# A change to a kernel

A Trainium2 kernel in Tile. Each change is traced through the code before it is run; then its result is given, and at the end why.

## The inputs

From the reference program:

~~~python
D_MODEL = 1024
BATCH = 1
SEQ = 512
DEPTH = 2
GRID_W = 64
CTX_LEN = 256
HEAD_DIM = 64
N_GROUPS = 4
GROUP_W = D_MODEL // N_GROUPS
A_HEADS = GROUP_W // HEAD_DIM
A_KV_HEADS = A_HEADS // 2
A_WINDOW = 128
BLK = 128
CONV_CH = GROUP_W
CONV_K = 31
C_HEADS = GROUP_W // HEAD_DIM
C_QK_DIM = HEAD_DIM // 2
C_V_DIM = HEAD_DIM
D_HEADS = GROUP_W // HEAD_DIM
NA_KH = 8
NA_KW = 16
FFN_HIDDEN = -(-8 * D_MODEL // (3 * 256)) * 256
PROJ_SIZES = (A_HEADS * HEAD_DIM, A_KV_HEADS * HEAD_DIM, A_KV_HEADS * HEAD_DIM,
              2 * CONV_CH,
              C_HEADS * 2 * C_QK_DIM, C_HEADS * 2 * C_QK_DIM, C_HEADS * C_V_DIM,
              D_HEADS * HEAD_DIM, D_HEADS * HEAD_DIM, D_HEADS * HEAD_DIM)
IN_WIDTH = sum(PROJ_SIZES)
SPLIT_IDX = tuple(int(v) for v in np.cumsum(PROJ_SIZES)[:-1])
MIX_WIDTH = A_HEADS * HEAD_DIM + CONV_CH + C_HEADS * C_V_DIM + D_HEADS * HEAD_DIM
ROPE_BASE = 10000.0
EPS = 1e-6
NEG_INF = -1e30
_drawn_inputs = setup_inputs
def setup_inputs(seed: int = 0) -> dict:
    key = jax.random.key(seed)
    ks = jax.random.split(key, 25)
    nrm = lambda k, shape, s: jax.random.normal(k, shape, jnp.float32) * s
    D, F = D_MODEL, FFN_HIDDEN
    return {
        'x': nrm(ks[0], (BATCH, SEQ, D), 1.0),
        'c': nrm(ks[1], (BATCH, D), 1.0),
        'ctx': nrm(ks[2], (BATCH, CTX_LEN, D), 1.0),
        'c_ctx': nrm(ks[3], (D,), 1.0),
        'norm1_g': 1.0 + nrm(ks[4], (DEPTH, D), 0.1),
        'norm2_g': 1.0 + nrm(ks[5], (DEPTH, D), 0.1),
        'w_ada': nrm(ks[6], (DEPTH, D, 6 * D), 0.5 * D ** -0.5),
        'b_ada': nrm(ks[7], (DEPTH, 6 * D), 0.02),
        'w_in': nrm(ks[8], (DEPTH, D, IN_WIDTH), D ** -0.5),
        'w_out': nrm(ks[9], (DEPTH, MIX_WIDTH, D), MIX_WIDTH ** -0.5),
        'attn_sink': nrm(ks[10], (DEPTH, A_HEADS), 1.0),
        'conv_w': nrm(ks[11], (DEPTH, CONV_K, 1, CONV_CH), CONV_K ** -0.5),
        'conv_b': nrm(ks[12], (DEPTH, CONV_CH), 0.02),
        'conv_ln_g': 1.0 + nrm(ks[13], (DEPTH, CONV_CH), 0.1),
        'conv_ln_b': nrm(ks[14], (DEPTH, CONV_CH), 0.02),
        'diff_lq1': nrm(ks[15], (DEPTH, C_QK_DIM), 0.1),
        'diff_lk1': nrm(ks[16], (DEPTH, C_QK_DIM), 0.1),
        'diff_lq2': nrm(ks[17], (DEPTH, C_QK_DIM), 0.1),
        'diff_lk2': nrm(ks[18], (DEPTH, C_QK_DIM), 0.1),
        'diff_subln_g': 1.0 + nrm(ks[19], (DEPTH, C_V_DIM), 0.1),
        'na_rpb': nrm(ks[20], (DEPTH, D_HEADS, 2 * NA_KH - 1, 2 * NA_KW - 1), 0.1),
        'w_gate': nrm(ks[21], (DEPTH, D, F), D ** -0.5),
        'w_up': nrm(ks[22], (DEPTH, D, F), D ** -0.5),
        'w_down': nrm(ks[23], (DEPTH, F, D), F ** -0.5),
        'final_g': 1.0 + nrm(ks[24], (D,), 0.1),
    }
def setup_inputs(seed=0):
    import zlib
    import numpy as np
    out = dict(_drawn_inputs(seed))
    spreads = {}
    factors = {'norm1_g': 2.672,
     'attn_sink': 64.0,
     'conv_b': 8.0,
     'conv_ln_g': 3.744,
     'conv_ln_b': 8.0,
     'diff_lq1': 8.0,
     'diff_lk1': 8.0,
     'diff_lq2': 8.0,
     'diff_lk2': 7.139,
     'diff_subln_g': 3.607,
     'na_rpb': 8.0}
    for name, (base, spread) in spreads.items():
        noise = np.random.default_rng([zlib.crc32(name.encode()), seed]).standard_normal(out[name].shape)
        drawn = base * np.exp(spread * noise) if base else spread * noise
        out[name] = __import__('jax').numpy.asarray(drawn.astype(out[name].dtype))
    for name, factor in factors.items():
        out[name] = (out[name] * factor).astype(out[name].dtype)
    return out
~~~

## The kernel

This version passes the check below. Parts that the changes do not touch are left out, as marked.

~~~python
import contextlib
import math
import numpy as np
import concourse.bass as bass
import concourse.tile as tile
from concourse import mybir
F32 = mybir.dt.float32
F32R = mybir.dt.float32r
AF = mybir.ActivationFunctionType
ALU = mybir.AluOpType
AX = mybir.AxisListType
PSUM = bass.MemoryType.PSUM
DRAM = bass.MemoryType.DRAM
P = 128
D = 1024
NK = D // P
SEQ = 512
CTX = 256
NT = SEQ + CTX
DEPTH = 2
# ... lines 21 to 24 left out
BIG = 1e30
# ... lines 26 to 35 left out
HPW = PADC + SEQ + PADC + CTX + PADC
ACW = SEQ + PADC + CTX
# ... lines 38 to 41 left out
class Hybrid:
# ... lines 43 to 56 left out
        else:
            kw["side"] = side
        return self.tc.alloc_tile_pool(**kw)
    def tl(self, pool, shape, tag, bufs=1, dt=F32):
        self.n += 1
        return pool.tile(list(shape), dt, tag=tag, name=f"{tag}_{self.n}", bufs=bufs)
    PSUM_TAGS = {
        "flat": {"ada": (512, 2), "ps": (1024, 3)},
        "t": {"pt": (512, 2)},
# ... lines 66 to 71 stand in the diff
        w, n, pool = self.ptags[tag]
        return self.tl(pool, [P, w], tag, n)
    def psum_push(self, mode):
        pool = self.pool("psum", space=PSUM)
        self.pstack.append(pool)
        for tag, (w, n) in self.PSUM_TAGS[mode].items():
            self.ptags[tag] = (w, n, pool)
    def psum_pop(self):
        self.pstack.pop().release()
    def dma(self, out, in_):
        self.nc.sync.dma_start(out, in_)
    def ps2(self, tag):
        w = self.ptags[tag][0] // 2
        a = self.ps(tag)
        return [a[:, 0:w], a[:, w:2 * w]]
    def burst_of(self, todo):
        for n, f in enumerate(todo):
# ... lines 89 to 95 left out
    def bcast(self, ap1d, n):
        return bass.AP(ap1d.tensor, ap1d.offset, ap=[[0, P], [1, n]])
    def pow_m05(self, out, in_, w):
        self.nc.gpsimd.tensor_tensor(out, in_, self.mhalf[:, 0:w], op=ALU.pow)
    def load_raw(self, src):
        raw = self.tl(self.wst, [P, 1024], "wraw", 3)
        self.dma(raw.rearrange("p (k f) -> p k f", f=src.shape[-1]) if len(src.shape) == 3 else raw, src)
# ... lines 103 to 105 left out
    def split_tiles(self, pool=None, tag="w", bufs=3):
        pool = pool or self.wst
        hi = self.tl(pool, [P, 1024], tag + "hi", bufs, F32R)
        lo = self.tl(pool, [P, 1024], tag + "lo", bufs, F32R)
        return hi, lo
    def split(self, hi, lo, src, scale=None, pool=False):
        nc = self.nc
        if scale is None:
            nc.scalar.copy(hi, src)
            eng = nc.gpsimd if pool else nc.vector
            eng.tensor_tensor(lo, src, f32(hi), op=ALU.subtract)
        else:
            nc.scalar.activation(hi, src, AF.Copy, scale=scale)
            nc.vector.scalar_tensor_tensor(lo, src, scale, f32(hi), op0=ALU.mult, op1=ALU.subtract)
    def ahead(self, w, c0):
        self.pre[w.tensor.name, w.offset, c0] = self.w_unit(w, c0)
    def w_unit(self, w, c0, pool=False):
        got = self.pre.pop((w.tensor.name, w.offset, c0), None)
# ... lines 124 to 126 left out
        hi, lo = self.split_tiles()
        self.split(hi, lo, raw, None, pool)
        k8 = lambda a: a.rearrange("p (k f) -> p k f", f=P)
        return k8(hi), k8(lo)
    def w_mixed(self, w, c0):
        raws = [self.load_raw(self.w_cols(w, c0)), self.load_raw(self.w_cols(w, c0 + P))]
        k8 = lambda a: a.rearrange("p (k f) -> p k f", f=P)
        for part in range(2):
            hi, lo = self.split_tiles()
            for g in range(2):
                o = lambda a: k8(a)[:, :, g * 64:g * 64 + 64]
                self.split(o(hi), o(lo), k8(raws[g])[:, :, part * 64:part * 64 + 64])
            yield k8(hi), k8(lo)
    def mm3(self, out, st, mv, first, last):
        mm = self.nc.tensor.matmul
        mm(out, st[0], mv[0], start=first, stop=False)
        mm(out, st[0], mv[1], start=False, stop=False)
        mm(out, st[1], mv[0], start=False, stop=last)
    def setup(self):
# ... lines 146 to 152 left out
        self.drp = self.pool("dram", space=DRAM)
        self.lay = [{} for _ in range(DEPTH)]
# ... lines 155 to 157 left out
        self.psum_push("t")
        self.psum_push("x")
        self.ada_tag = "pt"
        tp = self.tp = self.pool("x", "left")
        crow = self.tl(tp, [16, P], "crow")
        self.dma(crow[0:8, :], t["c"].rearrange("o (k p) -> (o k) p", p=P))
        self.dma(crow[8:16, :], t["c_ctx"].rearrange("(k p) -> k p", p=P))
        self.ident = self.tl(self.cpool, [P, P], "ident")
        self.dma(self.ident, t["eye"])
# ... lines 167 to 170 left out
        self.cstat = self.tl(self.cpool, [P, NK, 32], "cstat")
        nc.vector.memset(self.cstat, 0.0)
        ct = self.tl(tp, [16, P], "ctanh")
        nc.scalar.activation(ct, crow, AF.Tanh, scale=0.5)
        nc.vector.scalar_tensor_tensor(ct, ct, 1.0, crow, op0=ALU.add, op1=ALU.mult)
        pt = self.ps("pt")
        nc.tensor.transpose(pt[:, 0:16], ct, self.ident[:16, :16])
        for v in range(2):
# ... lines 179 to 184 stand in the diff
        pt = self.ps("pt")
        nc.tensor.transpose(pt[:, 0:32], rows, self.ident[:32, :32])
        self.gcol = self.tl(self.cpool, [P, 32], "gcol")
        nc.vector.tensor_copy(self.gcol, pt[:, 0:32])
    def setup_late(self, pool):
        nc, t = self.nc, self.t
        scr = self.tl(pool, [P, NT], "PT", 4)
        self.cs = self.tl(self.cpool, [P, C_END], "cst")
        self.dma(self.cs, t["cst"])
        self.perm = self.tl(self.cpool, [P, 256], "perm")
        self.dma(self.perm, t["perm"])
        rows = scr[0:16, 0:P]
        nc.vector.memset(rows, 0.0)
        for i, g in enumerate(("conv_b", "conv_ln_g", "conv_ln_b")):
            self.dma(rows[4 * i:4 * i + 4, :], t[g].rearrange("l (k p) -> (l k) p", p=P))
        for i in range(2):
            self.dma(rows[12:14, i * 64:i * 64 + 64], t["diff_subln_g"])
        pt = self.ps("pt")
# ... lines 203 to 206 left out
        self.dma(wrow, t["conv_w"].rearrange("l k o (c p) -> (l k o c) p", p=P))
        pt = self.ps("pt")
# ... lines 209 to 214 left out
        for i, g in enumerate(("diff_lq1", "diff_lq2", "diff_lk1", "diff_lk2")):
            self.dma(lv[:, i].rearrange("p l c -> p (l c)"), self.bcast(t[g].rearrange("l c -> (l c)"), DEPTH * 32))
        pr = scr[:, 4 * P:5 * P].rearrange("p (a l c) -> p a l c", a=2, l=DEPTH)
        nc.vector.tensor_tensor(pr, lv[:, 0:2], lv[:, 2:4], op=ALU.mult)
        ls = self.tl(self.cpool, [P, 2, DEPTH], "ls")
        nc.vector.tensor_reduce(ls, pr, axis=AX.X, op=ALU.add)
# ... lines 221 to 224 left out
        self.dma(sk, self.bcast(t["attn_sink"].rearrange("l h -> (l h)"), 4 * DEPTH))
# ... lines 226 to 236 left out
        self.dma(z[:, 32:63], t["na_rpb"].rearrange("l h a b -> (l h a) b"))
        self.rpd = self.tl(self.drp, [120, RPW], "rpd")
# ... lines 239 to 252 left out
        self.dma(b4, bass.AP(src.tensor, src.offset, ap=[[P, 4], [0, 32], [1, P]]))
# ... lines 254 to 257 left out
        ps = self.ps(self.ada_tag)
# ... lines 259 to 280 left out
        pt = self.ps(self.ada_tag)
# ... lines 282 to 342 left out
    def norm_pair(self, l, i, xns, pr, H, pool, tag=None, tmps=None):
# ... lines 344 to 350 left out
    def unit(self, w, H, nctx, order=None, split_lat=False):
        lat = self.ps("pu")
        ctx = self.ps("pu")[:, 0:256] if nctx else None
# ... lines 354 to 364 left out
        for o, c0, c1 in groups:
            for k in range(NK):
                st = (w[0][:, k, :], w[1][:, k, :])
                if c0 == CTX0:
                    mv = [H[i][k // 4][:, k % 4, c0:c1] for i in range(2)]
                else:
                    mv = [hk(k, i, c0, c1) for i in range(2)]
                self.mm3(o, st, mv, k == 0, k == NK - 1)
        return lat, ctx
    def abreast(self, ws, outs, H, groups, by_k):
# ... lines 375 to 377 left out
        for k, n, g in todo:
            x, c0, c1 = groups[g]
# ... lines 380 to 384 left out
        outs, two = [], self.ps2("sc")
# ... lines 386 to 390 left out
                outs.append((self.ps("pu"), self.ps("pu")[:, 0:256] if nctx else None))
# ... lines 392 to 408 left out
        sw = self.ps("pt")
# ... lines 410 to 412 left out
    QKB = 12
    def qk_unit(self, u, H, ctx, scale, pool, rope=None, order=None):
        hi, lo = (self.tl(pool, [P, NT], "qk", self.QKB, F32R) for _ in range(2))
        lat, cx = self.unit(u, H, ctx, order)
# ... lines 417 to 421 left out
    def v_turned(self, u, pool, dst):
        lat, ctx = u
# ... lines 424 to 428 left out
    def split2(self, hi, lo, u, scale=None):
        lat, ctx = u
# ... lines 431 to 452 left out
    def v_units(self, w, c0, H, out, pool=False):
        ws = []
        for i in range(2):
            raw = self.load_raw(w.rearrange("(k p) f -> p k f", p=P)[:, 4 * i:4 * i + 4, c0:c0 + 256])
            hi, lo = self.split_tiles()
# ... lines 458 to 465 left out
            ps = self.ps("pu")
# ... lines 467 to 478 left out
        for nm, c0, sc, cx in (("q", CQ, QSC_C, l == 0), ("k", CK, None, True)):
# ... lines 480 to 487 left out
    def proj_b(self, l, H, pool, u):
        nc, t = self.nc, self.t
        w = t["w_in"][l]
        cx = l == 0
# ... lines 492 to 499 left out
        for a0, a1, _, i in parts:
# ... lines 501 to 512 left out
        for nm, c0, sc in (("q", DQ, QSC_AD), ("k", DK, None)):
# ... lines 514 to 525 left out
    def pv(self, parts, dest):
        nc = self.nc
        po = self.ps(self.pv_tag)
        n = len(parts[0])
        self.burst_of([lambda i=i, j=j: nc.tensor.matmul(po[64 * j:64 * j + 64, 0:P], *parts[j][i], start=(i == n - 1),
                                                         stop=(i == 0)) for i in reversed(range(n)) for j in range(2)])
        src = po[:, 0:P]
        if len(dest.shape) == 3:
            src = src.rearrange("p (r c) -> p r c", r=dest.shape[1])
        nc.scalar.copy(dest, src)
    def mm_rows(self, outs, qs, ks, rows):
        return [lambda o=o, q=q[a][r], k=k[b][r], i=i: self.nc.tensor.matmul(o, q, k, start=(i == 0), stop=(i == 2))
                for i, (a, b) in enumerate(((0, 0), (0, 1), (1, 0))) for o, q, k, r in zip(outs, qs, ks, rows)]
    def blk(self, PT, i):
        return PT[:, i * P:(i + 1) * P]
    def c_attn(self, l, u):
# ... lines 542 to 546 left out
        Q, K = self.qkc["q", u], self.qkc["k", u]
        for n in range(6 if l == 0 else 4):
            lat = n < 4
            w = NT if lat else CTX
            nb = w // P
            PT = []
            for j in range(2):
                h = 2 * u + j
                rows = [slice(64 * j + 32 * m, 64 * j + 32 * m + 32) for m in range(2)]
                pss = self.ps2("sc")
                qs = [[a[:, n * P:(n + 1) * P] for a in Q]] * 2
# ... lines 558 to 585 left out
        for pr in range(3 if l == 0 else 2):
            pt = self.ps('pu')
# ... lines 588 to 606 left out
            pb = self.ps('pu')
# ... lines 608 to 618 left out
    HALVES = (slice(0, 64), slice(64, 128))
    def ctx_attn(self, Q, K, vts, sinks, dest, tag):
        nc = self.nc
        pss = self.ps2(tag)
        kc = [[a[:, SEQ:NT] for a in K]] * 2
        qs = lambda e: [[a[:, SEQ + e * P:SEQ + (e + 1) * P] for a in Q]] * 2
        self.burst_of([f for e in range(2) for f in
                       self.mm_rows([ps[:, e * 256:(e + 1) * 256] for ps in pss], qs(e), kc, self.HALVES)])
        PT = []
        for ps, sinkn in zip(pss, sinks):
            S = self.a_s()
# ... lines 630 to 652 left out
    def d_bias(self, l, h, pool):
# ... lines 654 to 659 left out
        mk = self.maskd.rearrange("p (t b k c) -> p t b k c", t=3, b=2, k=8)
# ... lines 661 to 669 left out
    def d_attn(self, l, pool, u):
        nc = self.nc
        vh = lambda tb, j: self.VD[:, tb, (2 * u + j) * 64:(2 * u + j) * 64 + 64]
        Q, K = self.qkd["q", u], self.qkd["k", u]
        nbs = [self.d_bias(l, 2 * u + j, pool) for j in range(2)]
        yv = self.yg["D"][:, u]
        dest = yv[:, 0:SEQ].rearrange("p (r g c) -> p g r c", r=8, g=4)
        v2 = lambda a: a.rearrange("p (a k) -> p a k", a=2)
        for g in range(4):
            pss = self.ps2("sd")
            qs = [[a[:, g * P:(g + 1) * P] for a in Q]] * 2
            def win(a):
                if g:
                    return a[:, (g - 1) * P:(g + 1) * P]
                return bass.AP(a.tensor, a[:, 3 * P:4 * P].offset, ap=[list(a.ap[0]), [-3 * P, 2], [1, P]])
            self.burst_of([lambda o=o, j=j, i=i, q=qs[j][x][r], k=f(K[y][r]): nc.tensor.matmul(
                               pss[j][:, o:o + 256], q, k, start=(i == 0), stop=(i == 2))
                           for o, f in ((0, win), (256, lambda a: a[:, SEQ:NT]))
                           for i, (x, y) in enumerate(((0, 0), (0, 1), (1, 0))) for j, r in enumerate(self.HALVES)])
            ty = (0, 1, 1, 2)[g]
            PT = []
            for j in range(2):
                n0 = nbs[j][:, ty].rearrange("p b k c -> p (b k c)")
                bias = bass.AP(n0.tensor, n0.offset, ap=[list(n0.ap[0]), [(3 - ty) * 256, 2], [1, 256]])
                S = self.a_s()
                nm = self.small(1, "dnm")
                nc.vector.tensor_tensor_reduce(out=v2(S[:, 0:512]), in0=v2(pss[j][:, 0:512]), in1=bias,
                                               scale=1.0, scalar=HUGE, op0=ALU.add, op1=ALU.min, accum_out=nm)
                ls = self.small(1, "dls")
                nc.scalar.activation(S[:, 0:512], S[:, 0:512], AF.Exp, scale=-1.0, bias=nm, accum_out=ls)
                PT.append(self.a_pt())
                self.soft_dst(S, 512, ls, PT[j], self.tr_tag)
                yield
            tbs = ((3, 0), (0, 1), (1, 2), (2, 3))[g] + (4, 5)
            self.pv([[(vh(tb, j), self.blk(PT[j], s)) for s, tb in enumerate(tbs)] for j in range(2)], dest[:, g])
        if l == 0:
            yield from self.ctx_attn(Q, K, [lambda tb, j=j: vh(tb, j) for j in range(2)], (None, None),
                                     yv[:, SEQ:NT], "sd")
    def soft_dst(self, S, w, ls, PT, tag):
# ... lines 709 to 711 left out
        nc.gpsimd.tensor_tensor(S[:, 0:w], S[:, 0:w], r.to_broadcast([P, w]), op=ALU.mult)
        self.tr_copy([S[:, b * P:(b + 1) * P] for b in range(w // P)], PT, tag)
    def a_attn(self, l, x):
        nc = self.nc
        q_ = self.lay[l]
        vh = lambda tb, g: self.VA[:, tb, g * 64:g * 64 + 64]
        mk = self.maska
        Q, K = self.qka["q", x], self.qka["k"]
        sinks = [q_["sinkn"][:, 2 * g + x:2 * g + x + 1] for g in range(2)]
        yv = self.yg["A"][:, x]
        for n in range(4):
            lo, hi = max(0, n - 1), min(3, n + 1)
# ... lines 724 to 745 stand in the diff
                nc.scalar.activation(S[:, 0:w + 1], S[:, 0:w + 1], AF.Exp, scale=-1.0, bias=nm, accum_out=ls)
# ... lines 747 to 756 stand in the diff
        acc = self.tl(self.cv, [P, ACW], "accd", 1)
        hp = self.hp[u]
        for k in range(CONV_K):
            wc = self.wcol[:, l * 62 + 2 * k + u:l * 62 + 2 * k + u + 1]
            if k == 0:
                nc.scalar.activation(acc[:, 0:w], hp[:, 0:w], AF.Identity, scale=wc,
                                     bias=self.vcol[:, 2 * l + u:2 * l + u + 1])
            elif k < CONV_K - 1:
                with self.after():
                    nc.vector.scalar_tensor_tensor(acc[:, 0:w], hp[:, k:k + w], wc, acc[:, 0:w], op0=ALU.mult, op1=ALU.add)
            else:
                for a0, a1, c0 in ((0, SEQ, 0), (SEQ, NT, ACW - CTX))[:1 if l else 2]:
                    c1 = c0 + a1 - a0
                    nc.vector.scalar_tensor_tensor(self.yg["B"][:, u, a0:a1], hp[:, k + c0:k + c1], wc, acc[:, c0:c1],
                                                   op0=ALU.mult, op1=ALU.add)
            yield
    def after(self):
        return self.tc.issue_after(self.behind.ins) if self.behind else contextlib.nullcontext()
    def conv_norm(self, l, pool):
# ... lines 776 to 779 left out
        for n in range(nt):
            pt = self.ps('pu')
            for u in range(2):
                nc.tensor.transpose(pt[:, u * P:(u + 1) * P], self.yg["B"][:, u, n * P:(n + 1) * P], self.ident)
            st = self.small(6, "bst", 4)
            nc.vector.bn_stats(st, pt[:, 0:256])
            mv = self.small(2, "bmv", 4)
            nc.vector.bn_aggr(mv, st)
            rs = self.small(1, "brs", 4)
            nc.vector.tensor_scalar(rs, mv[:, 1:2], EPS, None, op0=ALU.add)
            self.pow_m05(rs, rs, 1)
            if n == 0:
                x6 = self.tl(pool, [P, 6, 256], "V", 1)
            xn = x6[:, n]
            nc.vector.tensor_scalar(xn, pt[:, 0:256], mv[:, 0:1], rs, op0=ALU.subtract, op1=ALU.mult)
            xns.append(xn)
            yield 1.0
        for u in range(2):
            for n0, n1 in ((0, 4), (4, 6))[:1 if l else 2]:
                pt = self.ps('pu')
# ... lines 800 to 802 left out
                y = self.yg["B"][:, u, n0 * P:n1 * P]
                nc.scalar.activation(y, pt[:, 0:wd], AF.Identity, scale=q["hln"](u),
                                     bias=q["hln"](2 + u))
                th = self.tl(pool, [P, 512], "rt", 4)
                nc.scalar.activation(th[:, 0:wd], y, AF.Tanh)
                nc.vector.scalar_tensor_tensor(y, th[:, 0:wd], 1.0, y, op0=ALU.add, op1=ALU.mult)
                yield 1.0
    def beside(self, main, side, nm, ns):
        k = i = 0
        for _ in main:
            i += 1
            while k * nm < ns * i:
                next(side, None)
                k += 1
        for _ in side:
            pass
    def take(self, gen, n):
        for _ in range(n):
            yield next(gen)
    def chain(self, *gens):
        for g in gens:
            yield from g
    def mix2(self, a, b, n, rest=True):
        for c in a:
            for _ in range(n):
                next(b, None)
            yield c
        if rest:
            for _ in b:
                pass
    def load_wo(self, l, wo, pool, ks):
        for k in ks:
            wout = self.t["w_out"][l]
            if k < 2:
                raw = self.tl(self.wst, [P, 1024], "wraw", 3)
                for g in range(2):
                    r = (2 * g + k) * 64
                    self.dma(raw[g * 64:(g + 1) * 64, :], wout[r:r + 64, :])
            else:
                raw = self.load_raw(wout[k * P:(k + 1) * P, :])
# ... lines 843 to 849 stand in the diff
        for v in range(nv):
            g = self.tl(pool, [P, D], f"g{i}{v}")
            self.dma(g, self.bcast(self.modg[l, i, v], D))
            res.append(g)
        return res
    def add_gated(self, x, ps, g, pool):
        nc = self.nc
        tmp = self.tl(pool, [P, D], "gt", self.ngt)
        nc.vector.tensor_tensor(tmp, ps, g, op=ALU.mult)
        eng = nc.gpsimd if self.npg % 4 < self.pg else nc.vector
        self.npg += 1
        eng.tensor_tensor(x, x, tmp, op=ALU.add)
# ... lines 862 to 866 left out
    def layer(self, l):
        nc, t = self.nc, self.t
        self.tr_tag = ("ptd", "pt")[l]
        cx = l == 0
        nt = 6 if cx else 4
        tags = "left" if l else "right"
        order = [(4, 5), (0, 1), (2, 3)]
        if l == 0:
# ... lines 875 to 877 left out
            xs = [self.tl(xp, [P, D], f"x{i}") for i in range(6)]
            self.burst, self.an = 1, 0
# ... lines 880 to 882 left out
            for i in (4, 5, 0, 1, 2, 3):
                src = t["ctx"][0, (i - 4) * P:(i - 3) * P] if i >= 4 else t["x"][0, i * P:(i + 1) * P]
                self.dma(xs[i], src)
# ... lines 886 to 889 left out
            for _ in adas:
                pass
            H = self.alloc_h(hTp)
        else:
            hTp, H = self.hTp, self.H
            xp, xs = self.xp, self.xs
# ... lines 896 to 899 left out
        if l == 0:
            xts = [self.tl(yp, [P, 2, NT], "y" + n) for n in "ABCD"]
            for pr in order:
                xns = self.norm_rows([xs[i] for i in pr], npool)
                for kh in range(2):
# ... lines 905 to 909 left out
                    for a in range(2):
                        dst = xts[2 * kh + a][:, :, pr[0] * P:pr[0] * P + 256]
                        (nc.scalar.copy if a else nc.vector.tensor_copy)(dst, pt[:, 2 * a:2 * a + 2, :])
            self.psum_pop()
            for kt in range(NK):
                x, hi, lo = xts[kt // 2][:, kt % 2, :], H[0][kt // 4][:, kt % 4, :], H[1][kt // 4][:, kt % 4, :]
                tmp = self.tl(npool, [P, HW_], "ntmp", 3)
                for v, c0, c1, o in ((1, SEQ, NT, CTX0), (0, 0, SEQ, 0)):
                    sh, gs = self.mcol(0, 0, v, kt)
                    nc.scalar.activation(hi[:, o:o + c1 - c0], x[:, c0:c1], AF.Identity, scale=gs, bias=sh)
                    nc.vector.tensor_scalar(tmp[:, o:o + c1 - c0], x[:, c0:c1], gs, sh, op0=ALU.mult, op1=ALU.add)
                nc.vector.tensor_copy(hi[:, SEQ:CTX0], f32(hi[:, 0:16]))
                nc.vector.tensor_copy(tmp[:, SEQ:CTX0], tmp[:, 0:16])
                (nc.gpsimd if kt % 4 in (1, 3) else nc.vector).tensor_tensor(lo, tmp, f32(hi), op=ALU.subtract)
        if l:
            self.psum_pop()
            self.psum_push("t")
        self.psum_push("u")
        self.psum_push("c")
        self.first_units(l, H, self.B0, cx, l == 0,
                         l and (lambda: self.norm_pair(1, 0, self.rows, order[0], H, npool, "pt")))
        npool.release()
        if l == 1:
            for i in range(4):
                self.dma(self.xpark[i], xs[i])
# ... lines 935 to 938 left out
        self.yg = {n: self.tl(yp, [P, 2, NT], "y" + n) for n in "ABCD"}
        c1 = self.c1 = self.pool("mixc", "left")
        self.cv = self.pool("conv", "left")
        self.VC = self.tl(c1, [P, 6, 256], "V", 1)
        self.VA = self.tl(c1, [P, 6, P], "VA", 1)
        self.load, self.act_evac, self.behind = [0, 0], True, None
        def taps():
            for u in range(2):
                yield from self.conv_taps(l, c1, u)
        tp = taps()
        for u in range(2):
            for _ in self.mix2(self.proj_b(l, H, c1, u), tp if u else iter(()), 3, False):
                pass
            if l + u == 0:
                self.setup_late(c1)
        self.burst, self.ada_tag, self.atags = 0, "pt", [("wraw", 3, F32, self.wst)]
        adas = self.ada_gen([(0, 3)] if l == 0 else [])
        for _ in self.mix2(self.mix2(self.proj_c(l, H, c1, 0), tp, 4, False), adas, 2, False):
            pass
# ... lines 958 to 964 stand in the diff
            for _ in tp:
                pass
            self.cv.release()
# ... lines 968 to 974 stand in the diff
                              self.VD[:, :, u * P:(u + 1) * P])
                yield
        def rest():
            yield from pa
# ... lines 979 to 991 stand in the diff
                    self.chain(self.proj_c(l, H, c1, 1), self.proj_d(l, H, c1, 0)), 2 * nq, 4)
        self.beside(self.mix2(self.c_attn(l, 1), tp, 1 + l, False), d_rest(), 2 * nq, 4)
        self.psum_pop()
        self.psum_push("e")
# ... lines 996 to 1006 stand in the diff
        self.psum_pop()
        self.psum_pop()
        self.psum_pop()
        self.psum_push("flat")
        wop2 = self.pool("wo", "right")
        xp = self.pool("x", "left")
        xs = [self.tl(xp, [P, D], f"x{i}") for i in range(nt)]
        for i in range(nt):
            if l == 0:
                src = t["ctx"][0, (i - 4) * P:(i - 3) * P] if i >= 4 else t["x"][0, i * P:(i + 1) * P]
            else:
                src = self.xpark[i]
# ... lines 1019 to 1025 stand in the diff
        self.ada_tag, self.burst, self.atags = "ada", 0, [("wraw", 3, F32, self.wst), ("araw", 1, F32, op)]
        adas = self.ada_gen([(0, 4)] if l == 0 else [])
        for f, nm in ((0, "w_gate"), (0, "w_up"), (1, "w_gate")):
# ... lines 1029 to 1053 stand in the diff
                    next(adas, None)
        for _ in adas:
            pass
        op.release()
        wop2.release()
        wop.release()
        if l == 0:
            yp.release()
        h2p = self.pool("h2", "right")
        H2 = [[self.tl(h2p, [P, 4, NT if cx else SEQ], f"h2{i}{j}", 1, F32R) for j in range(2)] for i in range(2)]
        def side_by_side(pr):
            self.abreast(ws, [[ps[:, pr[0] * P:pr[0] * P + 256]] for ps in pss], H2, [(0, pr[0] * P, pr[0] * P + 256)], False)
        for pr in prs:
            while len(rows) < 2:
                rows += self.norm_rows([xs[pr[len(rows)]]], npool)
            self.norm_pair(l, 1, rows[:2], pr, H2, npool, "ada", tmps if pr == prs[0] else None)
            rows = rows[2:]
            if pr == prs[0]:
                first = [(0, "w_gate"), (0, "w_up"), (1, "w_gate")]
                pss = [self.ps() for _ in first]
                ws = [self.w_unit(t[nm][l], f * P) for f, nm in first]
                first = dict(zip(first, pss))
            else:
                side_by_side(prs[prs.index(pr) - 1])
        side_by_side(prs[-1])
        npool.release()
        if cx:
# ... lines 1081 to 1083 left out
        self.ngt, self.pg = 1 if cx else 4, 1
        nz = 4 if cx else 5
        g2 = None
        W = NT if cx else SEQ
        fin = None
        self.atags, self.lazy = [("araw", 2 if cx else 3, F32, fp)], 1
        adas = self.ada_gen([(0, 5), (1, 0), (1, 1), (1, 2), (1, 3), (1, 4)] if cx else [(1, 5)])
        f0 = 0
        for part in (4, 2, 4, 4, 4, 4):
            fs = list(range(f0, f0 + part))
            f0 += part
            zs, wds = [], []
            for f in fs:
                pss = []
                for nm in ("w_gate", "w_up"):
                    ps = first.pop((f, nm), None)
                    if ps is None:
                        w = self.w_unit(t[nm][l], f * P)
                        ps = self.ps()
                        for c0, c1 in [(512, 768)] * cx + [(0, 512)]:
                            for k in range(NK):
                                st = (w[0][:, k, :], w[1][:, k, :])
                                hk = [H2[i][k // 4][:, k % 4, c0:c1] for i in range(2)]
# ... lines 1107 to 1116 left out
                hi, lo = self.split_tiles(fp, "wd", 4)
# ... lines 1118 to 1133 left out
            for pr in order[1:] + order[:1] if cx and last else order if cx else order[1:]:
                for i in pr:
# ... lines 1136 to 1142 left out
                    for n, (j, c) in enumerate(steps):
                        if early and n == len(steps) // 2 and i == pr[1] and len(rows) > 2:
                            self.norm_pair(1, 0, rows[:2], (pr[0] - 2, pr[1] - 2), self.H, self.npool)
                            rows = rows[2:]
                        z, w = zs[j], wds[j]
                        self.mm3(ps[:, c], (z[0][:, i * P:(i + 1) * P], z[1][:, i * P:(i + 1) * P]),
                                 (w[0][:, c], w[1][:, c]), j == 0, j == len(fs) - 1)
                    if not final:
                        self.add_gated(xs[i], ps, g2[int(i >= 4)], fp)
                        if early:
                            rows += self.norm_rows([xs[i]], self.npool)
                        continue
                    if fin is None:
                        fin = self.tl(fp, [P, D], "fg")
                        self.dma(fin, self.bcast(t["final_g"], D))
                    ss = self.small(2, "fss", 4)
                    tmp, junk = self.tl(fp, [P, D], "gt", self.ngt), self.tl(fp, [P, D], "junk", 1)
                    for n, c in enumerate(halves):
                        nc.vector.tensor_tensor(tmp[:, c], ps[:, c], g2[0][:, c], op=ALU.mult)
                        nc.vector.tensor_tensor(xs[i][:, c], xs[i][:, c], tmp[:, c], op=ALU.add)
                        nc.scalar.activation(junk[:, c], xs[i][:, c], AF.Square, accum_out=ss[:, n:n + 1])
                    rs = self.small(1, "rs")
                    nc.vector.tensor_tensor(rs, ss[:, 0:1], ss[:, 1:2], op=ALU.add)
                    nc.vector.tensor_scalar(rs, rs, 1.0 / D, EPS, op0=ALU.mult, op1=ALU.add)
                    self.pow_m05(rs, rs, 1)
                    for n, c in enumerate(halves):
                        nc.vector.scalar_tensor_tensor(tmp[:, c], xs[i][:, c], rs, fin[:, c], op0=ALU.mult, op1=ALU.mult)
                        self.dma(self.out[0, i * P:(i + 1) * P, c], tmp[:, c])
# ... lines 1171 to 1174 left out
        self.xp, self.xs, self.rows = xp, xs, rows
        if l == DEPTH - 1:
# ... lines 1177 to 1180 left out
            self.psum_pop()
            self.drp.release()
def _constants():
    c = np.zeros((P, C_END), np.float32)
    perm = np.zeros((P, 2, P), np.float32)
    tt = np.arange(SEQ)
    row = (tt // GW).astype(np.float32)
    col = (tt % GW).astype(np.float32)
    for dim, cc, ss in ((64, C_CA, C_SA), (32, C_CC, C_SC)):
        nf = dim // 4
        inv = (np.float32(10000.0) ** (-np.arange(nf, dtype=np.float32) / np.float32(nf))).astype(np.float32)
        ang = np.concatenate([row[:, None] * inv, col[:, None] * inv], axis=1)
        p = np.arange(P)
        idx = p % (dim // 2)
        sgn = np.where(p % dim < dim // 2, 1.0, -1.0).astype(np.float32)
        c[:, cc:cc + SEQ] = np.cos(ang).astype(np.float32).T[idx]
        c[:, ss:ss + SEQ] = np.sin(ang).astype(np.float32).T[idx] * sgn[:, None]
# ... lines 1198 to 1205 stand in the diff
    tcols[0] = np.where(cc < 8, 56 + cc, cc - 8)
    for ty, (g, wins) in enumerate(((0, (0, 1)), (1, (1, 2)), (3, (3, 0)))):
        for p in range(P):
            cq = 16 * g + p % 16
            cs = min(max(cq - 8, 0), GW - 16)
# ... lines 1211 to 1217 stand in the diff
def kernel(**inputs):
    import concourse.bacc as _bacc
    from concourse.bass_utils import run_bass_kernel_spmd as _run
    nc = _bacc.Bacc("TRN2", target_bir_lowering=False, num_devices=1, dynamic_dma_scratch_size=1024)
    arrays, t = {}, {}
    for name in _INS:
        arrays[name] = np.ascontiguousarray(inputs[name])
    arrays.update(_constants())
    for name, a in arrays.items():
        t[name] = nc.dram_tensor("in_" + name, a.shape, mybir.dt.from_np(a.dtype), kind="ExternalInput").ap()
    out = nc.dram_tensor("out_0", (1, SEQ, D), F32, kind="ExternalOutput").ap()
# ... lines 1229 to 1232 left out
~~~

## The check

Each version is built for the chip and then run in the instruction-level simulator with its race detector on. The run must end, and the outputs must be finite and agree with the reference within bounds. A version can fail by a data race, a semaphore race, a deadlock, NaN or inf, wrong values, a read of memory that it has not written, or a refusal by the build. The simulator fills memory that was never written with NaN and refuses most reads of bytes that still belong to an earlier tile. Tile gives a tile its slot at its first write; tiles of one tag take their slots in the order in which the code first writes them, while other ready work may be reordered; a deadlock over slots is found when the kernel is built.

## Change 1, to the kernel above

~~~diff
--- before.py
+++ after.py
@@ -66,6 +66,7 @@
         "x": {"ps": (1024, 3)},
         "u": {"pu": (512, 2)},
         "c": {"sc": (2048, 1)},
+        "a": {"sc": (1536, 1), "pq": (512, 1)},
         "e": {"sd": (1024, 1), "ptd": (512, 2)},
     }
     def ps(self, tag="ps"):
@@ -179,6 +180,7 @@
             nc.vector.tensor_scalar(self.cstat[:, :, v], pt[:, v * 8:v * 8 + 8], 0.5, None, op0=ALU.mult)
         self.modg = self.tl(self.drp, [DEPTH, 2, 2, D], "modg")
         self.xpark = self.tl(self.drp, [4, P, D], "xpark")
+        self.opark = self.tl(self.drp, [6, P, D], "opark")
         rows = self.tl(tp, [32, P], "nrow")
         for i, g in enumerate(("norm1_g", "norm2_g")):
             self.dma(rows[i * 16:i * 16 + 16, :], t[g].rearrange("l (k p) -> (l k) p", p=P))
@@ -724,22 +726,25 @@
             wl = (hi - lo + 1) * P
             w = wl + CTX
             qs = [[a[:, n * P:(n + 1) * P] for a in Q]] * 2
-            pss = self.ps2("sc")
+            sc = self.ps("sc")
+            pss = [sc[:, 512 - wl:768], sc[:, 768:1024 + wl]]
+            lat, cx = [pss[0][:, 0:wl], pss[1][:, CTX:w]], [pss[0][:, wl:w], pss[1][:, 0:CTX]]
             self.burst_of(
-                self.mm_rows([ps[:, 512 - wl:512] for ps in pss], qs, [[a[:, lo * P:(hi + 1) * P] for a in K]] * 2, self.HALVES)
-                + self.mm_rows([ps[:, 512:768] for ps in pss], qs, [[a[:, SEQ:NT] for a in K]] * 2, self.HALVES))
+                self.mm_rows(lat, qs, [[a[:, lo * P:(hi + 1) * P] for a in K]] * 2, self.HALVES)
+                + self.mm_rows(cx, qs, [[a[:, SEQ:NT] for a in K]] * 2, self.HALVES))
             PT = []
             for g in range(2):
                 S = self.a_s()
                 nc.vector.tensor_copy(S[:, w:w + 1], sinks[g])
                 nm = self.small(1, "nm")
-                sv, pv = S[:, 0:w], pss[g][:, 512 - wl:768]
-                if n == 3:
+                sv, pv = S[:, 0:w], pss[g]
+                b0 = (0 if g else 2) + (n == 0 and not g)
+                if n == 3 * (1 - g):
                     v2 = lambda a: a.rearrange("p (a k) -> p a k", a=2)
                     sv, pv = v2(sv), v2(pv)
-                    mv = bass.AP(mk.tensor, mk.offset, ap=[list(mk.ap[0]), [384, 2], [1, 256]])
+                    mv = bass.AP(mk.tensor, mk[:, b0 * P:].offset, ap=[list(mk.ap[0]), [384, 2], [1, 256]])
                 else:
-                    mv = mk[:, 640 - w:640]
+                    mv = mk[:, b0 * P:b0 * P + w]
                 nc.vector.tensor_tensor_reduce(out=sv, in0=pv, in1=mv, scale=1.0, scalar=sinks[g],
                                                op0=ALU.add, op1=ALU.min, accum_out=nm)
                 ls = self.small(1, "ls")
@@ -747,10 +752,28 @@
                 PT.append(self.a_pt())
                 self.soft_dst(S, w, ls, PT[g], "pt")
                 yield
-            self.pv([[(vh(tb, g), self.blk(PT[g], s)) for s, tb in enumerate(list(range(lo, hi + 1)) + [4, 5])]
+            lats = list(range(lo, hi + 1))
+            self.pv([[(vh(tb, g), self.blk(PT[g], s)) for s, tb in enumerate([4, 5] + lats if g else lats + [4, 5])]
                      for g in range(2)], yv[:, n * P:(n + 1) * P])
         if l == 0:
             yield from self.ctx_attn(Q, K, [lambda tb, g=g: vh(tb, g) for g in range(2)], sinks, yv[:, SEQ:NT], "sc")
+    def out_part(self, l, wo, pool, c2, order):
+        for n, i in enumerate(order):
+            yh, yl = (self.tl(pool, [P, 512], "rt", 4).bitcast(F32R).rearrange("p (k t) -> p k t", k=4) for _ in range(2))
+            for gi, gn in enumerate("BC"):
+                self.split(yh[:, 2 * gi:2 * gi + 2, :], yl[:, 2 * gi:2 * gi + 2, :], self.yg[gn][:, :, i * P:(i + 1) * P])
+            y = self.tl(pool, [P, 6, 256], "V", 1) if n % 2 else self.tl(c2, [P, 6, 256], "VD", 1)
+            y = y.rearrange("p a c -> p (a c)")[:, 0:D]
+            for hf in range(2):
+                c = slice(hf * 512, hf * 512 + 512)
+                ps = self.ps("pq")
+                for k in range(2, 6):
+                    self.mm3(ps, (yh[:, k - 2, :], yl[:, k - 2, :]), (wo[k][0][:, c], wo[k][1][:, c]), k == 2, k == 5)
+                nc = self.nc
+                nc.scalar.copy(y[:, c], ps)
+                if hf:
+                    self.dma(self.opark[i], y)
+                yield
     def conv_taps(self, l, pool, u):
         nc = self.nc
         w = ACW if l == 0 else SEQ
@@ -843,7 +866,7 @@
             hi = self.tl(pool, [P, D], f"wohi{k}", 1, F32R)
             lo = self.tl(pool, [P, D], f"wolo{k}", 1, F32R)
             self.split(hi, lo, raw)
-            wo.append((hi, lo))
+            wo[k] = (hi, lo)
             yield 1.0
     def gate_bcast(self, l, i, nv, pool):
         res = []
@@ -958,7 +981,7 @@
         for _ in adas:
             pass
         held = {}
-        wo, wa = [], (6, 2)[l]
+        wo = {}
         nq = 6 if cx else 4
         def d_rest():
             yield from self.proj_d(l, H, c1, 1)
@@ -968,7 +991,7 @@
             self.act_evac = False
             c2 = held["c2"] = self.pool("mixd", "left")
             self.VD = self.tl(c2, [P, 6, 256], "VD", 1)
-            self.maskd = self.tl(c2, [P, 768], "mask")
+            self.maskd = self.tl(c2, [P, 896], "mask")[:, 0:768]
             self.dma(self.maskd, t["maskd"])
             for u in range(2):
                 self.v_turned(self.unit(self.w_unit(t["w_in"][l], DV + u * P, True), H, True, "k"), c1,
@@ -979,13 +1002,16 @@
             self.half = 0
             hTp.release()
             held["wop"] = self.pool("wo", "right")
-            self.maska = self.tl(held["c2"], [P, 768], "mask")
+            self.maska = self.tl(held["c2"], [P, 896], "mask")
             self.dma(self.maska[:, 0:640], t["maska"])
+            nc.gpsimd.memset(self.maska[:, 640:896], 0.0)
             yield from self.c_norm(l, c1)
+            yield from self.load_wo(l, wo, held["wop"], range(2, 6))
         def more():
-            self.burst, self.ada_tag = 15, ("pu", "pt")[l]
+            self.burst, self.ada_tag = 15, "pq"
             self.atags = [("wraw", 3, F32, self.wst), ("whi", 3, F32R, self.wst), ("wlo", 3, F32R, self.wst)]
-            yield from self.load_wo(l, wo, held["wop"], range(wa))
+            yield from self.out_part(l, wo, c1, held["c2"], tiles)
+            yield from self.load_wo(l, wo, held["wop"], range(2))
             yield from self.ada_gen([] if l else [(0, 2)])
         self.half = 0
         self.beside(self.mix2(self.c_attn(l, 0), tp, 2, False),
@@ -996,11 +1022,13 @@
         dn = 10 if cx else 8
         pa = self.proj_a(l, H, c1)
         self.beside(self.d_attn(l, held["c2"], 0), self.mix2(self.take(pa, 3), self.conv_norm(l, c1), 4), dn, 3)
-        self.beside(self.d_attn(l, held["c2"], 1), rest(), dn, 4 if cx else 3)
+        self.beside(self.d_attn(l, held["c2"], 1), rest(), dn, 8 if cx else 7)
         self.psum_pop()
-        self.psum_push("c")
+        self.psum_push("a")
         self.pv_tag = "pu"
-        self.beside(self.chain(self.a_attn(l, 0), self.a_attn(l, 1)), more(), 2 * dn, (12, 3)[l])
+        prs = order if cx else order[1:]
+        tiles = [i for pr in prs for i in pr]
+        self.beside(self.chain(self.a_attn(l, 0), self.a_attn(l, 1)), more(), 2 * dn, (16, 10)[l])
         wop = held["wop"]
         held["c2"].release()
         c1.release()
@@ -1019,7 +1047,7 @@
             self.dma(xs[i], src)
         npool = self.pool("norm", "left")
         self.nxn, self.ntmp = 3 if cx else 4, 2
-        for _ in self.load_wo(l, wo, wop2, range(wa, NK)):
+        for _ in self.load_wo(l, wo, wop2, range(6, NK)):
             pass
         op = self.pool("out", "left")
         self.ngt, self.pg = 2, 0
@@ -1029,25 +1057,27 @@
             self.ahead(t[nm][l], f * P)
         g1 = self.gate_bcast(l, 0, 2 if cx else 1, op)
         rows = []
-        prs = order if cx else order[1:]
         for pr in prs:
             for i in pr:
-                yh = self.tl(op, [P, NK, P], "yh", 2, F32R)
-                yl = self.tl(op, [P, NK, P], "yl", 2, F32R)
-                for gi, gn in enumerate("ABCD"):
+                yh = self.tl(op, [P, 4, P], "yh", 2, F32R)
+                yl = self.tl(op, [P, 4, P], "yl", 2, F32R)
+                part = self.tl(op, [P, D], "part", 2)
+                self.dma(part, self.opark[i])
+                for gi, gn in enumerate("AD"):
                     self.split(yh[:, 2 * gi:2 * gi + 2, :], yl[:, 2 * gi:2 * gi + 2, :],
                                self.yg[gn][:, :, i * P:(i + 1) * P])
                 ps = self.ps()
-                for k in range(NK):
-                    if i == 3 and k == wa:
+                for k in range(4):
+                    if i == 3 and k == 2:
                         for _ in adas:
                             pass
                         tmps = self.norm_mod(l, 1, rows[:2], prs[0], npool, "ada")
                     for hf in range(2):
                         c = slice(hf * 512, hf * 512 + 512)
-                        self.mm3(ps[:, c], (yh[:, k, :], yl[:, k, :]), (wo[k][0][:, c], wo[k][1][:, c]),
-                                 k == 0, k == NK - 1)
-                self.add_gated(xs[i], ps, g1[int(i >= 4)], op)
+                        self.mm3(ps[:, c], (yh[:, k, :], yl[:, k, :]), [a[:, c] for a in wo[(0, 1, 6, 7)[k]]],
+                                 k == 0, k == 3)
+                nc.vector.tensor_tensor(part, ps, part, op=ALU.add)
+                self.add_gated(xs[i], part, g1[int(i >= 4)], op)
                 if len(rows) < self.nxn:
                     rows += self.norm_rows([xs[i]], npool)
                 for _ in range(4):
@@ -1198,8 +1228,8 @@
         perm[p, 0 if dim == 64 else 1, p ^ (dim // 2)] = 1.0
     i = np.arange(P)
     ma = np.zeros((P, 5, P), np.float32)
-    ma[:, 0] = np.where(i[None, :] >= i[:, None], 0.0, BIG)
-    ma[:, 2] = np.where(i[None, :] <= i[:, None], 0.0, BIG)
+    ma[:, 2] = np.where(i[None, :] >= i[:, None], 0.0, BIG)
+    ma[:, 4] = np.where(i[None, :] <= i[:, None], 0.0, BIG)
     md = np.full((P, 3, 2, 8, 16), BIG, np.float32)
     cc = np.arange(16)
     tcols = {j: 16 * j - 8 + cc for j in (1, 2, 3)}
@@ -1211,7 +1241,8 @@
             for b, j in enumerate(wins):
                 ok = (tcols[j] >= cs) & (tcols[j] < cs + 16)
                 md[p, ty, b] = np.where(ok, 0.0, BIG)[None, :]
-    return {"cst": c, "eye": np.eye(P, dtype=np.float32), "perm": perm.reshape(P, 256), "maska": ma.reshape(P, 640), "maskd": md.reshape(P, 768)}
+    return {"cst": c, "eye": np.eye(P, dtype=np.float32), "perm": perm.reshape(P, 256), "maska": ma.reshape(P, 640),
+            "maskd": md.reshape(P, 768)}
 _INS = ["x", "c", "ctx", "c_ctx", "norm1_g", "norm2_g", "w_ada", "b_ada", "w_in", "w_out", "attn_sink", "conv_w",
         "conv_b", "conv_ln_g", "conv_ln_b", "diff_lq1", "diff_lk1", "diff_lq2", "diff_lk2", "diff_subln_g", "na_rpb",
         "w_gate", "w_up", "w_down", "final_g"]
~~~

### Trace

1. The hunks, in order.
- PSUM_TAGS gains mode "a": "sc" 1536 fp32 (3 banks), "pq" 512 (1 bank).
- `setup`: new DRAM tile `opark` [6, P, D].
- `a_attn`: one `sc` tile holds both heads; new `lat`, `cx` slices, mask offset `b0`; `pv` block order flips for g=1.
- New `out_part`: tags "rt", "V", "VD", "pq"; writes `opark[i]`.
- `load_wo` and `wo` become a dict.
- "mask" tiles grow to 896 columns; `maska[:, 640:896]` is zeroed on GpSimd.
- `rest` loads wo 2..5; `more` runs `out_part`, wo 0..1, and ada on "pq".
- `beside` ratios change; `psum_push("a")`; `prs` is defined earlier and `tiles` is added.
- wop2 loads wo 6..7; the output loop uses groups A and D and adds `part`.
- `ma` masks move to blocks 2 and 4.

2. PSUM space. "t" is 2 banks, "u" 2 banks, "a" 3+1 = 4 banks: 8 in total, the same as with "c" (2048 fp32, 4 banks). It fits.

3. Matmul output slices in `a_attn`. Banks are columns 0-511, 512-1023, 1024-1535.
- n=0: wl=256, w=512. `lat[0]` = 256:512, `cx[0]` = 512:768, `cx[1]` = 768:1024, `lat[1]` = 1024:1280.
- n=1, 2: wl=384. `lat[0]` = 128:512, `lat[1]` = 1024:1408.
- n=3: as n=0.
Each output lies inside one bank, and the highest column, 1408, is under 1536.

4. Do two groups share a bank? `cx[0]` (512:768) and `cx[1]` (768:1024) are both in bank 1. `HALVES` slices the operands' partitions (K=64), while each output has 128 query rows, so both cover all four quadrants. `mm_rows` loops `for i ... for o, q, k, r in zip(...)`, so its list is: cx0 i=0 start, cx1 i=0 start, cx0 i=1, cx1 i=1, cx0 i=2, cx1 i=2. Before the change the two heads sat at 512:768 and 1536:1792, banks 1 and 3. That separation is removed.

5. Written bits of bank 1, in list order. The Trainium skill, "PSUM — Partial Sum Buffer", states that a first matmul clears the bits of the whole bank on the quadrants it writes, and that a later matmul without the flag overwrites where the bit is clear, with no error raised.
- cx0 i=0: clears bank 1, writes qhi·khi to 512:768, sets those bits.
- cx1 i=0: clears bank 1 again, 512:768 included, and writes 768:1024.
- cx0 i=1: bits clear, so qhi·klo overwrites qhi·khi.
- cx0 i=2: adds qlo·khi.
Head g=0 loses the leading term of its context scores for every n, both x, both layers. On a chip the scores become near zero: finite, and far from the reference. The body of `burst_of` is partly left out; its printed line walks `enumerate(todo)` in order.

6. Bank conflict between row tiles. cx0 reads operand partitions 0:64 and cx1 reads 64:128, so they are different PE row tiles, issued as neighbours. The same page states that different row tiles may not access one bank at the same time, that software must synchronise them, and that two such writes into one bank and quadrant raise the collision error. The Trainium skill, "TensorE: Matmul & The Clock Gate", states that matmuls in distinct row groups run concurrently, starting a few nanoseconds apart; program order of start and end does not keep them from overlapping. Tile gives two TensorE instructions queue order only, so no data dependency adds a wait. No printed line orders cx0 i=0 against cx1 i=0. This is met at layer 0, x=0, n=0, at the second `cx` matmul, one instruction before the overwrite of step 5 and long before any output comparison.

7. `ctx_attn` with tag "sc". `ps2` now halves 1536: w=768. Head 0 writes 0:256 and 256:512 (bank 0). Head 1 writes 768:1024 (bank 1) and 1024:1280 (bank 2). No output crosses a bank and no bank is shared by the heads; e=0 finishes before e=1 starts in bank 0. Clean.

8. Mask indices. Blocks are [0, 0, prev, 0, next, 0, 0], the last two from the memset.
- g=0, n=0: b0=3, blocks 3..6 = self, next, ctx, ctx.
- g=0, n=1: b0=2, blocks 2..6 = prev, self, next, ctx, ctx; the end is 896, in bounds.
- g=0, n=3: blocks 2,3 then +384 gives 5,6 = prev, self, ctx, ctx.
- g=1, n=0: blocks 0,1 then 3,4 = ctx, ctx, self, next.
- g=1, n=1: blocks 0..4. g=1, n=3: blocks 0..3 = ctx, ctx, prev, self.
All match the score layouts, and `[4, 5] + lats if g else lats + [4, 5]` matches the g=1 order. All 896 columns are written: 0:640 by DMA, 640:896 by the memset, which targets SBUF and is legal on GpSimd.

9. Is `wo[2..5]` present when `out_part` runs? `beside` ends with `for _ in side: pass`, so `rest` is drained first. `tiles` is assigned before `more()` starts. wo 0, 1 come in `more`, 6, 7 from wop2; "AD" with `(0, 1, 6, 7)` and "BC" with k 2..5 cover all eight row blocks.

10. Borrowed tags in `out_part`. "V" (1 slot) last held `self.VC` or `x6`, read by `c_attn` and `conv_norm`, both traced before `more`. "VD" is last read in `d_attn(…, 1)`. `a_attn` uses `VA`, a different tag. Trip 0 takes VD, trip 1 V, trip 5 V; from trip 2 on, each slot is freed by the `dma(self.opark[i], y)` of two trips earlier. "rt" takes 2 of 4 slots a trip, and all four k-blocks are written by `split`. The left-out parts of `c_norm` may hold these tags; they are not printed. No cycle shows.

11. "pq" is one bank with one slot; each `out_part` group starts at k==2 with its first matmul and is evacuated by `nc.scalar.copy` before the slot is reused. The lhsT spans all 128 partitions, so no row tiling occurs here.

12. `opark`. Layer 0 writes 4,5,0,1,2,3 and layer 1 writes 0..3; the reads use the same `prs`. It is a pool tile, so Tile orders write before read and the layer 1 rewrite after the layer 0 read. `tensor_tensor(part, ps, part)` has one PSUM input, which is legal.

13. SBUF. wop holds 6 pairs in both layers, up from 2 in layer 1 (+32 KiB per partition), after `hTp.release()`; layer 0 already held 6. The mask grows 512 bytes. In `op`, yh/yl shrink by 8 KiB and `part` adds 8 KiB. The total cannot be formed from the printed lines; a refusal is possible, not shown.

14. Weighing. Bank 1 of `sc` carries two faults on every trip: unsynchronised writes from two row tiles (step 6), and the cleared bits that drop qhi·khi (step 5). The conflict comes first in the instruction stream and the race detector runs during simulation. The forecast is a PSUM bank conflict, with a build refusal for space next.

Verdict before the run: it fails with a data race (chance of passing: 5 in 100).

### Result

The version failed with a data race.

~~~text
PsumBankConflict: PSUM bank conflict (core 0): PE WRITE(sc_784_3858) and the earlier PE WRITE(sc_784_3858) both use PSUM bank 5, partitions 0-31, and nothing orders them: the earlier instruction is PE instruction #2082 and engine PE is only synchronized with PE instructions through #2063. PSUM collision: two Tensor Engine matmuls from different row tiles (stationary operands at SBUF partitions 0 and 64, tiling mode 64x128) write the same PSUM bank quadrant (partitions 0-127 and 0-127) without ordering. The PE array runs different row tiles of one tiling mode concurrently; on trn2 this is NRT error 1004 (PSUM_COLLISION) at 4 or more fp32 columns per matmul and silently wrong sums at 1-2 columns.
Prior Instruction I-3865 :  PE Matmult out=[dt.float32@sc_784_3858_set+512:[[1536, 128], [1, 256]]] in=[dt.float32r@qk_547_2844_set+512:[[768, 64], [1, 256]], dt.float32r@qk_638_3229_set:[[768, 64], [1, 128]]] start_tensor_calc=True stop_tensor_calc=False tile_size=(64, 128) tile_position=(0, 0) 
Current Instruction I-3866 :  PE Matmult out=[dt.float32@sc_784_3858_set+768:[[1536, 128], [1, 256]]] in=[dt.float32r@qk_547_2844_set+49664:[[768, 64], [1, 256]], dt.float32r@qk_638_3229_set+49152:[[768, 64], [1, 128]]] start_tensor_calc=True stop_tensor_calc=False tile_size=(64, 128) tile_position=(64, 0) 
~~~

## Trying a fix

Step 6 found this fault: prior I-3865 is `cx0` i=0 at column 512, row tile 0; current I-3866 is `cx1` i=0 at column 768, row tile 64. Both lie in tile bank 1, named PSUM bank 5. A repair must order all of `cx[1]` after head 0 is complete and read.

~~~diff
--- before.py
+++ after.py
@@ -732,5 +732,5 @@
             self.burst_of(
                 self.mm_rows(lat, qs, [[a[:, lo * P:(hi + 1) * P] for a in K]] * 2, self.HALVES)
-                + self.mm_rows(cx, qs, [[a[:, SEQ:NT] for a in K]] * 2, self.HALVES))
+                + self.mm_rows(cx[:1], qs[:1], [[a[:, SEQ:NT] for a in K]], self.HALVES[:1]))
             PT = []
             for g in range(2):
@@ -748,4 +748,6 @@
                 nc.vector.tensor_tensor_reduce(out=sv, in0=pv, in1=mv, scale=1.0, scalar=sinks[g],
                                                op0=ALU.add, op1=ALU.min, accum_out=nm)
+                if g == 0:
+                    self.burst_of(self.mm_rows(cx[1:], qs[1:], [[a[:, SEQ:NT] for a in K]], self.HALVES[1:]))
                 ls = self.small(1, "ls")
                 nc.scalar.activation(S[:, 0:w + 1], S[:, 0:w + 1], AF.Exp, scale=-1.0, bias=nm, accum_out=ls)
~~~

Head 0's reduction waits for its matmuls and reads bank 1. Tile orders the later `cx[1]` writes after that read because the bank is shared, although the columns differ. This also puts the second bit clear after head 0's three products are consumed. The tile stays 1536 wide and no allocation is added. The left-out parts of `burst_of` and `ada_gen`, and values from `opark` that the stop hid, remain the risks. Chance of passing: 79 in 100.

The patched version passed the check.

The passing run confirms that nothing else in the check fails once `cx[1]` follows head 0's reduction; it was not run on a chip. The patch cures the fault and keeps the 1536-column "sc". It gives up issuing `cx[1]` beside head 0's matmuls. "A repair must order all of `cx[1]`" is too strong: separate banks, as at 512:768 and 1536:1792 before the change, need no such order.

## Why change 1 failed

The Trainium skill, "PSUM — Partial Sum Buffer", gives the rule: different row tiles may not access one bank at once, and software must synchronise them. These writes are 256 columns wide, above the 4 at which error 1004 was measured, so a chip would be harmed too (not run).

In the original kernel `ps2("sc")` on 2048 columns kept the heads' context scores two banks apart, so the same `mm_rows` order was safe.

The trace in hindsight. The forecast was right, and steps 4 and 6 decided it. Steps 4 to 6 rested on the partly left-out `burst_of`; the adjacent I-3865 and I-3866 confirm list order for that pair. Step 10 rested on the left-out `c_norm`, step 13 on an unformed total. The result settles both build doubts: the kernel built, so neither space nor a slot cycle refused it. The overwrite of step 5 follows from the written-bit rule but was never seen: the first run stopped at the conflict, and the order in the patched version removes both faults together. Its pass also bears out the mask, `opark` and `wo` reasoning of steps 8, 9 and 12.

To carry over. When a change packs PSUM outputs more tightly, map each matmul output to its 512-column bank and check whether two outputs in one bank that share a 32-partition quadrant come from operands at different start partitions (row tiles) with no wait between them, or from interleaved groups that each begin with `start=True`.
